# A change to a kernel

A Trainium2 kernel in Tile. Each change is traced through the code before it is run; then its result is given, and at the end why.

## The inputs

From the reference program:

~~~python
D_MODEL = 1024
BATCH = 1
SEQ = 2048
DEPTH = 1
HEAD_DIM = 64
A_HEADS = D_MODEL // 128
B_HEADS = D_MODEL // 256
C_HEADS = D_MODEL // 256
A_DIM = A_HEADS * HEAD_DIM
B_DIM = B_HEADS * HEAD_DIM
C_DIM = C_HEADS * HEAD_DIM
D_MIX = A_DIM + B_DIM + C_DIM
IN_SPLITS = (A_DIM, A_DIM, A_DIM, A_HEADS, 2 * B_DIM, B_DIM, B_HEADS, B_HEADS, B_DIM, C_DIM, C_DIM, C_DIM, C_DIM)
IN_WIDTH = 3 * A_DIM + A_HEADS + 4 * B_DIM + 2 * B_HEADS + 4 * C_DIM
Q_BLOCK = 128
MLSTM_CHUNK = 64
HGRN_CHUNK = 16
MLSTM_CONV = 4
FFN_CONV = 3
D_FF = ((8 * D_MODEL // 3 + 255) // 256) * 256
EPS = 1e-6
kernel_name = "hymba_fox_mlstm_hgrn2_trunk"
_drawn_inputs = setup_inputs
def setup_inputs(seed: int = 0) -> dict:
    key = jax.random.key(seed)
    ks = jax.random.split(key, 16)
    f32 = jnp.float32
    nrm = lambda k, shape, s: jax.random.normal(k, shape, f32) * s
    gate_offsets = jnp.concatenate([
        jnp.zeros((3 * A_DIM,), f32), jnp.linspace(1.0, 4.0, A_HEADS, dtype=f32),
        jnp.zeros((3 * B_DIM + B_HEADS,), f32), jnp.linspace(3.0, 6.0, B_HEADS, dtype=f32),
        jnp.zeros((B_DIM + 4 * C_DIM,), f32)])
    return {
        "x": nrm(ks[0], (BATCH, SEQ, D_MODEL), 1.0),
        "lb_logits": nrm(ks[1], (DEPTH, C_DIM), 0.5),
        "norm_mix_g": 1.0 + nrm(ks[2], (DEPTH, D_MODEL), 0.02),
        "w_in": nrm(ks[3], (DEPTH, D_MODEL, IN_WIDTH), D_MODEL ** -0.5),
        "b_in": nrm(ks[4], (DEPTH, IN_WIDTH), 0.02) + gate_offsets,
        "a_q_g": 1.0 + nrm(ks[5], (DEPTH, HEAD_DIM), 0.02),
        "a_k_g": 1.0 + nrm(ks[6], (DEPTH, HEAD_DIM), 0.02),
        "b_conv_w": nrm(ks[7], (DEPTH, MLSTM_CONV, 2 * B_DIM), MLSTM_CONV ** -0.5),
        "out_g": 1.0 + nrm(ks[8], (DEPTH, D_MIX), 0.02),
        "w_out": nrm(ks[9], (DEPTH, D_MIX, D_MODEL), D_MIX ** -0.5),
        "norm_ffn_g": 1.0 + nrm(ks[10], (DEPTH, D_MODEL), 0.02),
        "w_up": nrm(ks[11], (DEPTH, D_MODEL, 2 * D_FF), D_MODEL ** -0.5),
        "ffn_conv_w": nrm(ks[12], (DEPTH, FFN_CONV, 2 * D_FF), FFN_CONV ** -0.5),
        "ffn_conv_b": nrm(ks[13], (DEPTH, 2 * D_FF), 0.02),
        "w_down": nrm(ks[14], (DEPTH, D_FF, D_MODEL), D_FF ** -0.5),
    }
def setup_inputs(seed=0):
    import zlib
    import numpy as np
    out = dict(_drawn_inputs(seed))
    spreads = {}
    factors = {'a_q_g': 5.271, 'a_k_g': 5.204, 'out_g': 4.353, 'norm_ffn_g': 4.767, 'ffn_conv_b': 4.729}
    for name, (base, spread) in spreads.items():
        noise = np.random.default_rng([zlib.crc32(name.encode()), seed]).standard_normal(out[name].shape)
        drawn = base * np.exp(spread * noise) if base else spread * noise
        out[name] = __import__('jax').numpy.asarray(drawn.astype(out[name].dtype))
    for name, factor in factors.items():
        out[name] = (out[name] * factor).astype(out[name].dtype)
    return out
~~~

## The kernel

This version passes the check below. Parts that the changes do not touch are left out, as marked.

~~~python
from contextlib import ExitStack
import numpy as np
import concourse.bass as bass
import concourse.tile as tile
from concourse import mybir
from concourse._compat import with_exitstack
F32 = mybir.dt.float32
F32R = mybir.dt.float32r
BF16 = mybir.dt.bfloat16
U8 = mybir.dt.uint8
I32 = mybir.dt.int32
AF = mybir.ActivationFunctionType
ALU = mybir.AluOpType
AX = mybir.AxisListType
PSUM = bass.MemoryType.PSUM
DRAM = bass.MemoryType.DRAM
P = 128
T = 2048
D = 1024
DT = D // P
HD = 64
AH = 8
BH = 4
CH = 4
DFF = 2816
NP = DFF // P
BLK = 512
NBLK = T // BLK
HALF = 1024
EPS = 1e-6
NEG = -1e30
SB, PVB, PFB, SKEW, VB = 2, 1, 4, 2, 2
RZ, RA = 1.8, 2
LEAD0, LEAD = 6, 20
OFF_AQ, OFF_AK, OFF_AV, OFF_AF = 0, 512, 1024, 1536
OFF_BQK, OFF_BV, OFF_BI, OFF_BF, OFF_BO = 1544, 2056, 2312, 2316, 2320
OFF_CQ, OFF_CF, OFF_CI, OFF_CG = 2576, 2832, 3088, 3344
def shape_consts():
    i = np.arange(P)
    ident = np.eye(P, dtype=np.float32)
    mnat = np.where(i[None, :] > i[:, None], np.float32(NEG), np.float32(0)).astype(np.float32)
    mtr = np.where(i[None, :] < i[:, None], np.float32(NEG), np.float32(0)).astype(np.float32)
    s, t = i[:, None], i[None, :]
    masks = []
    h = 1
    while h < P:
        masks.append((s // (2 * h) == t // (2 * h)) & ((s // h) % 2 == 0) & ((t // h) % 2 == 1))
        h *= 2
    cmask = np.stack(masks, 0).astype(np.float32)
    selm = np.zeros((2 * BH, BH, P), np.float32)
    sel2 = np.zeros((BH, 2, P), np.float32)
    for h in range(BH):
        selm[BH + h, h, :] = 1.0
        sel2[h, h // 2, (h % 2) * HD : (h % 2 + 1) * HD] = 1.0
    return {
        "ident": ident,
        "mnat": mnat,
        "mtr": mtr,
        "cmask": cmask,
        "selm": selm,
        "sel2": sel2,
    }
class K:
    def __init__(self, ctx, tc, a, out):
        self.ctx, self.tc, self.nc, self.a, self.out = ctx, tc, tc.nc, a, out
        self.n = 0
    def nm(self, s):
        self.n += 1
        return f"{s}_{self.n}"
    def t(self, pool, shape, dt=F32, tag=None, bufs=None):
        kw = {} if bufs is None else {"bufs": bufs}
        return pool.tile(list(shape), dt, tag=tag, name=self.nm(tag), **kw)
def rms_scale(k, pool, out, ss, n, epsf, tag):
    nc = k.nc
    shp = list(ss.shape)
    ms = k.t(pool, shp, tag=tag + "m")
    h = k.t(pool, shp, tag=tag + "h")
    u = k.t(pool, shp, tag=tag + "u")
    nc.vector.tensor_scalar(out=ms, in0=ss, scalar1=1.0 / n, scalar2=EPS * epsf, op0=ALU.mult, op1=ALU.add)
    nc.vector.tensor_scalar(out=h, in0=ms, scalar1=-0.5, scalar2=None, op0=ALU.mult)
    nc.vector.tensor_scalar(
        out=out.bitcast(I32), in0=ms.bitcast(I32), scalar1=-0.5, scalar2=float(0x5F3759DF), op0=ALU.mult, op1=ALU.add
    )
    for _ in range(3):
        nc.vector.tensor_tensor(u, out, out, op=ALU.mult)
        nc.vector.tensor_tensor(u, u, h, op=ALU.mult)
        nc.vector.scalar_tensor_tensor(out, u, 1.5, out, op0=ALU.add, op1=ALU.mult)
def norm_to_T(k, pool, psum, ptag, x, gb, hi, lo, tok, xn=None):
    nc = k.nc
    ss = k.t(pool, [P, 1], tag="nss")
    if xn is None:
        xn = k.t(pool, [P, D], tag="xn")
        junk = xn
    else:
        junk = k.t(pool, [P, D], BF16, tag="z", bufs=3)
    nc.scalar.activation(junk, x, AF.Square, accum_out=ss)
    rstd = k.t(pool, [P, 1], tag="nrs")
    rms_scale(k, pool, rstd, ss, D, 1.0, "n")
    nc.vector.scalar_tensor_tensor(xn, x, rstd, gb, op0=ALU.mult, op1=ALU.mult)
    for q in range(2):
        ps = k.t(psum, [P, 4, P], tag=ptag, bufs=2)
        for j in range(4):
            dt = 4 * q + j
            nc.tensor.transpose(ps[:, j, :], xn[:, dt * P : (dt + 1) * P], k.ident)
        h = hi[:, 4 * q : 4 * q + 4, tok : tok + P]
        nc.scalar.activation(h, ps, AF.Copy)
        nc.vector.tensor_tensor(lo[:, 4 * q : 4 * q + 4, tok : tok + P], ps, h.bitcast(F32), op=ALU.subtract)
def load_split(k, wp, src, tag="w", n=2):
    nc = k.nc
    width = src.shape[1]
    hi = k.t(wp, [P, DT, width], F32R, tag=tag + "hi")
    lo = k.t(wp, [P, DT, width], F32R, tag=tag + "lo")
    for q in range(0, DT, n):
        raw = k.t(wp, [P, n, width], tag=tag + "raw")
        nc.sync.dma_start(raw, src[q * P : (q + n) * P, :].rearrange("(dt p) c -> p dt c", p=P))
        h = hi[:, q : q + n, :]
        nc.scalar.activation(h, raw, AF.Copy)
        nc.gpsimd.tensor_tensor(lo[:, q : q + n, :], raw, h.bitcast(F32), op=ALU.subtract)
    return hi, lo
def mm3(nc, out, lhs, rhs, n, lsl, rsl):
    for i in range(n):
        for j, (a, b) in enumerate(((0, 0), (0, 1), (1, 0))):
            nc.tensor.matmul(out, lsl(lhs[a], i), rsl(rhs[b], i), start=(i == 0 and j == 0), stop=(i == n - 1 and j == 2))
def z_norm(k, hf, pz, wp, psum, spare=()):
    hts = []
    for b in range(2):
        hi = k.t(pz, [P, DT, BLK], F32R, tag="hhi")
        lo = k.t(pz, [P, DT, BLK], F32R, tag="hlo")
        for tt in range(4):
            t0 = hf * HALF + b * BLK + tt * P
            xp, tag, bufs = ((wp, "wraw", 2), *spare)[(4 * b + tt) % (1 + len(spare))]
            x = k.t(xp, [P, D], tag=tag, bufs=bufs)
            k.nc.sync.dma_start(x, k.a["x"][0, t0 : t0 + P, :])
            norm_to_T(k, pz, psum, "t", x, k.gmix, hi, lo, tt * P, xn=x)
        hts.append((hi, lo))
    return hts
def z_groups(k, hf, hts, pz, wp, psum):
    nc = k.nc
    w_in, b_in = k.a["w_in"][0], k.a["b_in"][0]
    def nat_mm(ps, w, b, tt):
        mm3(nc, ps, hts[b], w, DT, lambda x, i: x[:, i, tt * P : (tt + 1) * P], lambda x, i: x[:, i, :])
    def ct_group(off, dst, r0, c):
        w = load_split(k, wp, w_in[:, off : off + 256], n=4)
        for b in range(2):
            for ct in range(2):
                ps = k.t(psum, [P, BLK], tag="w")
                mm3(nc, ps, w, hts[b], DT, lambda x, i: x[:, i, ct * P : (ct + 1) * P], lambda x, i: x[:, i, :])
                st = k.t(pz, [P, BLK], tag="z", bufs=3)
                nc.scalar.activation(st, ps, AF.Identity, bias=k.col[:, c + ct : c + ct + 1])
                t0 = hf * HALF + b * BLK
                nc.sync.dma_start(dst[r0 + ct * P : r0 + (ct + 1) * P, t0 : t0 + BLK], st)
                yield ct == 1
# ... lines 153 to 230 left out
    for i in order:
        for end in groups[i]:
            yield
            if end:
                break
def qk_norm_T(k, pz, psum, z, kind, g, t0):
    nc = k.nc
    hi = k.t(pz, [P, 2, 2 * P], F32R, tag="h", bufs=3)
# ... lines 239 to 245 left out
    nc.gpsimd.tensor_tensor(z8, z8, rstd.unsqueeze(2).broadcast_to([P, 8, HD]), op=ALU.mult)
    gcol = k.gq if kind == "q" else k.gk
    dhi, dlo = (k.s_qh, k.s_ql) if kind == "q" else (k.s_kh, k.s_kl)
    ps = k.t(psum, [P, 2, 2 * P], tag="t", bufs=2)
# ... lines 250 to 257 left out
    nc.scalar.activation(hi, ps, AF.Copy, scale=gcol)
    nc.vector.scalar_tensor_tensor(lo, ps, gcol, hi.bitcast(F32), op0=ALU.mult, op1=ALU.subtract)
    for dst, src in ((dhi, hi), (dlo, lo)):
# ... lines 261 to 263 left out
def log_sigmoid(k, lf, z):
    nc = k.nc
    n = z.shape[0]
    nc.vector.scalar_tensor_tensor(lf, z, -1.0, z, op0=ALU.mult, op1=ALU.max)
    nc.scalar.activation(lf, lf, AF.Tanh, scale=0.5)
    nc.scalar.activation(lf, lf, AF.Ln, scale=0.5, bias=k.half[0:n])
    nc.vector.scalar_tensor_tensor(lf, z, 0.0, lf, op0=ALU.min, op1=ALU.add)
def gates_a(k, pz, pr, blk):
    nc = k.nc
    A = slice(0, AH)
    def g(n, dt=F32):
        return k.t(pz, [P, BLK], dt, tag=f"g{n}", bufs=1)
    z, lf, cs, fc, fl = g(0), g(1), g(2), g(3, F32R), g(4, F32R)
# ... lines 277 to 285 left out
def gates_b(k, pz, pr, blk):
    nc = k.nc
    G, F = slice(0, 4), slice(32, 36)
    def g(n, dt=F32):
        return k.t(pz, [P, BLK], dt, tag=f"g{n}", bufs=1)
    def ch4(x):
        return x.rearrange("p (c l) -> p c l", l=P)
# ... lines 293 to 325 left out
def phase_b(k, blk, pb, psum):
    nc = k.nc
    t0 = blk * BLK
# ... lines 329 to 372 left out
        cs = slice(c * P, (c + 1) * P)
# ... lines 374 to 390 left out
        ps = [k.t(psum, [P, 2, P], tag="b") for _ in range(2)]
# ... lines 392 to 443 left out
    finish_heads(k, pb, num, r, gate, 1.0, t0, 512)
def finish_heads(k, pb, num, r, gate, epsf, t0, col):
    nc = k.nc
    sq = k.t(pb, [P, 16, HD], tag="p4", bufs=2)
    nc.scalar.activation(sq, num, AF.Square)
    ss = k.t(pb, [P, 16], tag="f_ss")
    nc.vector.tensor_reduce(ss, sq, axis=AX.X, op=ALU.add)
    if r is not None:
        nc.vector.tensor_tensor(ss, ss, r, op=ALU.mult)
        nc.vector.tensor_tensor(ss, ss, r, op=ALU.mult)
    s = k.t(pb, [P, 16], tag="f_s")
    rms_scale(k, pb, s, ss, HD, epsf, "f")
    if r is not None:
        nc.vector.tensor_tensor(s, s, r, op=ALU.mult)
    nc.vector.tensor_tensor(sq, num, s.unsqueeze(2).broadcast_to([P, 16, HD]), op=ALU.mult)
    nc.gpsimd.tensor_tensor(sq, sq, gate.rearrange("p c (h d) -> p (c h) d", d=HD), op=ALU.mult)
    nc.sync.dma_start(
        k.s_y[t0 // BLK][:, col : col + 256].rearrange("(tt p) c -> p tt c", p=P),
        sq.rearrange("p (c h) d -> p c (h d)", h=4),
    )
def phase_c(k, blk, pb, psum):
    nc = k.nc
    t0 = blk * BLK
    v = k.t(pb, [P, 4, 256], tag="v", bufs=VB)
    nc.sync.dma_start(v, k.s_n[t0 : t0 + BLK, 512:768].rearrange("(tt p) c -> p tt c", p=P))
    oc = k.t(pb, [P, 4, 2, 2, HD], tag="nd")
    for j in range(2):
        zq = k.t(pb, [P, BLK], tag="ld", bufs=2)
        nc.sync.dma_start(zq, k.s_c[j * P : (j + 1) * P, t0 : t0 + BLK])
        th = k.t(pb, [P, BLK], tag="ld", bufs=2)
        nc.sync.dma_start(th, k.s_c[256 + j * P : 256 + (j + 1) * P, t0 : t0 + BLK])
        nc.scalar.activation(th, th, AF.Tanh, scale=0.5)
        kk = k.t(pb, [P, BLK], tag="c", bufs=4)
        nc.vector.tensor_scalar(
            out=kk, in0=th, scalar1=k.lbn[:, j : j + 1], scalar2=k.lbb[:, j : j + 1], op0=ALU.mult, op1=ALU.add
        )
        tot = k.t(pb, [P, BLK], tag="c", bufs=4)
        nc.vector.tensor_scalar(
            out=tot, in0=th, scalar1=k.lbb[:, j : j + 1], scalar2=k.lba[:, j : j + 1], op0=ALU.mult, op1=ALU.add
        )
        q = k.t(pb, [P, BLK], tag="c", bufs=4)
        nc.scalar.activation(q, zq, AF.Tanh, scale=0.5)
        nc.vector.scalar_tensor_tensor(q, q, 1.0, zq, op0=ALU.add, op1=ALU.mult)
        att = [k.t(pb, [P, 4, P], tag="att", bufs=2) for i in range(2)]
        def level(lv):
            for i in range(2):
                r = slice(i * HD, (i + 1) * HD)
                ps = k.t(psum, [P, 4, P], tag="b")
                for c in range(4):
                    cs = slice(c * P, (c + 1) * P)
                    nc.tensor.matmul(ps[:, c, :], kk[r, cs], q[r, cs], start=True, stop=True)
                if lv < 0:
                    nc.vector.tensor_tensor(att[i], ps, k.cdiag.unsqueeze(1).broadcast_to([P, 4, P]), op=ALU.mult)
                else:
                    nc.vector.copy_predicated(att[i], k.cmask[:, lv, :].unsqueeze(1).broadcast_to([P, 4, P]), ps)
        level(-1)
        yield
        nc.vector.tensor_tensor(q, q, tot, op=ALU.mult)
        h, lv = 1, 0
        while h < P:
            level(lv)
            yield
            nb = BLK // (2 * h)
            t2 = tot.rearrange("p (n two) -> p n two", two=2)
            q3 = q.rearrange("p (n two h) -> p n two h", two=2, h=h)
            k3 = kk.rearrange("p (n two h) -> p n two h", two=2, h=h)
            nc.vector.tensor_tensor(
                q3[:, :, 1, :], q3[:, :, 1, :], t2[:, :, 0:1].broadcast_to([P, nb, h]), op=ALU.mult
            )
            nc.vector.tensor_tensor(
                k3[:, :, 0, :], k3[:, :, 0, :], t2[:, :, 1:2].broadcast_to([P, nb, h]), op=ALU.mult
            )
            nt = k.t(pb, [P, nb], tag=f"c_t{1 + lv % 2}")
            nc.vector.tensor_tensor(nt, t2[:, :, 0], t2[:, :, 1], op=ALU.mult)
            tot = nt
            h *= 2
            lv += 1
        for c in range(4):
            yield
            cs = slice(c * P, (c + 1) * P)
            po = [k.t(psum, [P, HD], tag="b") for _ in range(2)]
            for i in range(2):
                vh = v[:, c, (2 * j + i) * HD : (2 * j + i + 1) * HD]
                nc.tensor.matmul(po[i], att[i][:, c, :], vh, start=True, stop=False)
            for i in range(2):
                r = slice(i * HD, (i + 1) * HD)
                nc.tensor.matmul(po[i], q[r, cs], k.cstate[r, j, :], start=False, stop=True)
            for i in range(2):
                nc.scalar.activation(oc[:, c, j, i], po[i], AF.Copy)
            pk = k.t(psum, [P, P], tag="b")
            nc.tensor.transpose(pk, kk[:, cs], k.ident)
            kn = k.t(pb, [P, P], tag="c_kn")
            nc.scalar.activation(kn, pk, AF.Copy)
            pu = k.t(psum, [P, P], tag="b")
            nc.tensor.matmul(pu, kn, v[:, c, j * P : (j + 1) * P], start=True, stop=True)
            for i in range(2):
                r = slice(i * HD, (i + 1) * HD)
                nc.vector.scalar_tensor_tensor(
                    k.cstate[r, j, :],
# ... lines 543 to 548 left out
    gate = k.t(pb, [P, 4, 256], tag="p4", bufs=2)
    for c in range(0, 4, 2):
        gz = k.t(pb, [P, 2, 256], tag="ld", bufs=2)
        gc = gate[:, c : c + 2, :]
        nc.sync.dma_start(gz, k.s_n[t0 + c * P : t0 + (c + 2) * P, 768:1024].rearrange("(tt p) c -> p tt c", p=P))
        nc.scalar.activation(gc, gz, AF.Tanh, scale=0.5)
        nc.vector.scalar_tensor_tensor(gc, gc, 1.0, gz, op0=ALU.add, op1=ALU.mult)
    nc.gpsimd.tensor_tensor(gate, gate, k.gbc[:, 256:512].unsqueeze(1).broadcast_to([P, 4, 256]), op=ALU.mult)
    finish_heads(k, pb, oc.rearrange("p c j i d -> p (c j i) d"), None, gate, 4.0, t0, 768)
def att_prep(k, h, pa, psum, st):
    nc = k.nc
    r = slice(h * HD, (h + 1) * HD)
    QA, KA, QB, KB = (k.t(pa, [P, T], F32R, tag=t) for t in ("QA", "KA", "QB", "KB"))
    V = k.t(pa, [P, 16, 130], F32R, tag="V")
    st.update(QA=QA, KA=KA, QB=QB, KB=KB, V=V, h=h, o=None)
    def ld(dst, src):
        nc.sync.dma_start(dst.bitcast(F32), src)
    ld(QB[0:64], k.s_qh[r])
    ld(KB[0:64], k.s_kh[r])
    ld(QB[64:66], k.s_one[0:2])
    ld(KB[64:66], k.s_fc[h])
    ld(KB[66:67], k.s_one[2:3])
    ld(QA[0:64], k.s_qh[r])
    ld(QA[64:128], k.s_ql[r])
    ld(KA[0:64], k.s_kl[r])
    ld(KA[64:128], k.s_kh[r])
    ld(V, k.s_v[:, h, :].rearrange("(jt p) c -> p jt c", p=P))
    for qb in range(4):
        mx = k.t(pa, [P, 4, 4], tag="mx")
        if qb < 3:
            nc.vector.memset(mx, NEG)
        for i in range(4):
            q0 = qb * BLK + i * P
            for kb in range(qb + 1):
                last = kb == qb
                n = P * (i + 1) if last else BLK
                nn = max(n, 256)
                ps = k.t(psum, [P, BLK], tag="m", bufs=2)
                nc.tensor.matmul(
                    ps[:, 0:nn], QB[0:66, q0 : q0 + P], KB[0:66, kb * BLK : kb * BLK + nn], start=True, stop=not last
                )
                if last:
                    nc.tensor.matmul(ps[:, n - P : n], k.identb, k.mnat, start=False, stop=True)
                nc.vector.tensor_reduce(mx[:, i, kb : kb + 1], ps[:, 0:n], axis=AX.X, op=ALU.max)
                if i < 3 or not last:
                    yield
        m4 = k.t(pa, [P, 4], tag="m4")
        nc.vector.tensor_reduce(m4, mx, axis=AX.X, op=ALU.max)
        pm = k.t(psum, [4, P], tag="m", bufs=2)
        nc.tensor.transpose(pm, m4, k.ident)
        mr = k.t(pa, [4, P], F32R, tag="mr")
        nc.vector.tensor_copy(mr, pm)
        nc.sync.dma_start(
            QB[66:67, qb * BLK : (qb + 1) * BLK].bitcast(F32).rearrange("o (i q) -> o i q", q=P), mr.bitcast(F32)
        )
        yield
def att_scores(k, st, pa, psum, qb, j):
    nc = k.nc
    QA, KA, QB, KB = (st[x] for x in ("QA", "KA", "QB", "KB"))
    js = slice(j * P, (j + 1) * P)
    d = max(j - 4 * qb, 0)
    c0 = min(d * P, 256)
    q0 = d * P
    qs = slice(qb * BLK + c0, (qb + 1) * BLK)
    ps = k.t(psum, [P, BLK], tag="s", bufs=SB)
    nc.tensor.matmul(ps[:, c0:], KB[0:67, js], QB[0:67, qs], start=True, stop=False)
    nc.tensor.matmul(ps[:, c0:], KA[:, js], QA[:, qs], start=False, stop=j < 4 * qb)
    if j >= 4 * qb:
        nc.tensor.matmul(ps[:, q0 : q0 + P], k.identb, k.mtr, start=False, stop=d < 3)
        if d == 3:
            nc.tensor.matmul(ps[:, c0:q0], k.identb, k.allneg, start=False, stop=True)
    pf = k.t(pa, [P, BLK], tag="pf", bufs=PFB)
    nc.scalar.activation(pf[:, c0:], ps[:, c0:], AF.Exp)
    ph = k.t(pa, [P, BLK], F32R, tag="ph", bufs=PFB)
    if j % 2:
        nc.vector.tensor_copy(ph[:, c0:], pf[:, c0:])
    else:
        nc.scalar.activation(ph[:, c0:], pf[:, c0:], AF.Copy)
    pl = k.t(pa, [P, BLK], F32R, tag="pl", bufs=PFB)
    eng = nc.vector if j % 3 == 2 else nc.gpsimd
    eng.tensor_tensor(pl[:, c0:], pf[:, c0:], ph[:, c0:].bitcast(F32), op=ALU.subtract)
    return c0, ph, pl
def att_values(k, st, pa, psum, qb, j, c0, ph, pl):
    nc = k.nc
    V = st["V"]
    if j == 0:
        st["po"] = k.t(psum, [65, BLK], tag="pv", bufs=PVB)
        if qb == 0:
            st["o"] = k.t(pa, [P, 16, 65], tag="ao")
    po, o = st["po"], st["o"]
    nj = 4 * qb + 4
    nc.tensor.matmul(po[:, c0:], V[:, j, 0:65], ph[:, c0:], start=j == 0, stop=False)
    nc.tensor.matmul(po[0:64, c0:], V[:, j, 65:129], ph[:, c0:], start=False, stop=False)
    nc.tensor.matmul(po[:, c0:], V[:, j, 0:65], pl[:, c0:], start=False, stop=j == nj - 1)
    if j < nj - 1:
        return
    oT = k.t(pa, [65, BLK], tag="oT", bufs=1)
    nc.scalar.activation(oT, po, AF.Copy)
    pt = k.t(psum, [P, 4, 65], tag="m", bufs=2)
    for tt in range(4):
        nc.tensor.transpose(pt[:, tt, :], oT[:, tt * P : (tt + 1) * P], k.ident[0:65, 0:65])
    nc.vector.tensor_copy(o[:, 4 * qb : 4 * qb + 4, :], pt)
    if st["h"] == AH - 1:
        att_finish(k, st["h"], pa, o, 4 * qb, 4)
    elif qb == 3:
        att_finish(k, st["h"], pa, o, 0, 16)
def att_finish(k, h, pa, o, t0, n):
    nc = k.nc
    o = o[:, t0 : t0 + n, :]
    r = slice(h * HD, (h + 1) * HD)
    num = o[:, :, 0:64]
    rl = k.t(pa, [P, n], tag="rl")
    nc.vector.reciprocal(rl, o[:, :, 64])
    sq = k.t(pa, [P, n, HD], tag="asq", bufs=1)
    nc.scalar.activation(sq, num, AF.Square)
    ss = k.t(pa, [P, n], tag="ass")
    nc.vector.tensor_reduce(ss, sq, axis=AX.X, op=ALU.add)
    nc.vector.tensor_tensor(ss, ss, rl, op=ALU.mult)
    nc.vector.tensor_tensor(ss, ss, rl, op=ALU.mult)
    s = k.t(pa, [P, n], tag="as")
    rms_scale(k, pa, s, ss, HD, 1.0, "a")
    nc.vector.tensor_tensor(s, s, rl, op=ALU.mult)
    nc.vector.tensor_tensor(sq, num, s.unsqueeze(2).broadcast_to([P, n, HD]), op=ALU.mult)
    nc.gpsimd.tensor_tensor(sq, sq, k.ga[:, r].unsqueeze(1).broadcast_to([P, n, HD]), op=ALU.mult)
    for i in range(0, n, 4):
        nc.sync.dma_start(
            k.s_y[(t0 + i) // 4][:, h * HD : (h + 1) * HD].rearrange("(tt p) d -> p tt d", p=P), sq[:, i : i + 4, :]
        )
def attention(k, pa, psum):
    sts = [{} for _ in range(AH)]
    def preps():
        for h in range(AH):
            yield from att_prep(k, h, pa, psum, sts[h])
    prep = preps()
    for _ in range(LEAD0):
        next(prep)
        yield
    lead, pend = LEAD0, []
    for st in sts:
        for qb in range(4):
            for j in range(4 * qb + 4):
                pend.append((st, pa, psum, qb, j, *att_scores(k, st, pa, psum, qb, j)))
                if len(pend) > SKEW:
                    att_values(k, *pend.pop(0))
                for _ in range(2 if lead < LEAD else 1):
                    next(prep, None)
                    lead += 1
                lead -= 1
                yield
    for x in pend:
        att_values(k, *x)
    yield
def w_out_load(k, pw):
    nc = k.nc
    whi = k.t(pw, [P, DT, D], F32R, tag="wohi")
    wlo = k.t(pw, [P, DT, D], F32R, tag="wolo")
    for ct in range(DT):
        raw = k.t(pw, [P, D], tag="woraw")
        nc.sync.dma_start(raw, k.a["w_out"][0, ct * P : (ct + 1) * P, :])
        nc.scalar.activation(whi[:, ct, :], raw, AF.Copy)
        nc.gpsimd.tensor_tensor(wlo[:, ct, :], raw, whi[:, ct, :].bitcast(F32), op=ALU.subtract)
    return whi, wlo
def phase_out(k, w, po, psum):
    nc, a = k.nc, k.a
    order = list(range(8, 16)) + list(range(8))
    def load(i):
        y = k.t(po, [P, D], tag="yin")
        nc.sync.dma_start(y, k.s_y[i // 4][i % 4 * P : (i % 4 + 1) * P, :])
        nc.sync.dma_start(k.x2[:, i % 8, :], a["x"][0, i * P : (i + 1) * P, :])
        yh = k.t(po, [P, DT, P], F32R, tag="yh")
        yl = k.t(po, [P, DT, P], F32R, tag="yl")
        for q in range(2):
            ps = k.t(psum, [P, 4, P], tag="ty")
            for j in range(4):
                ct = 4 * q + j
                nc.tensor.transpose(ps[:, j, :], y[:, ct * P : (ct + 1) * P], k.ident)
            qs = slice(4 * q, 4 * q + 4)
            nc.scalar.activation(yh[:, qs, :], ps, AF.Copy)
            nc.vector.tensor_tensor(yl[:, qs, :], ps, yh[:, qs, :].bitcast(F32), op=ALU.subtract)
        return yh, yl
    def norm(i):
        j = i % 8
        norm_to_T(k, po, psum, "tn", k.x2[:, j, :], k.gffn, k.h2hi, k.h2lo, j * P)
        if i >= 8:
            ts = slice(j * P, (j + 1) * P)
            nc.sync.dma_start(k.s_x2[ts, :], k.x2[:, j, :])
            nc.sync.dma_start(k.s_hh[:, :, ts], k.h2hi[:, :, ts].bitcast(F32))
            nc.sync.dma_start(k.s_hl[:, :, ts], k.h2lo[:, :, ts].bitcast(F32))
    y = load(order[0])
    for n, i in enumerate(order):
        ynext = load(order[n + 1]) if n + 1 < len(order) else None
        x2 = k.x2[:, i % 8, :]
        for m in range(2):
            ps = k.t(psum, [P, BLK], tag="w", bufs=4)
            ns = slice(m * BLK, (m + 1) * BLK)
            mm3(nc, ps, y, w, DT, lambda v, c: v[:, c, :], lambda v, c: v[:, c, ns])
            nc.vector.tensor_tensor(x2[:, ns], ps, x2[:, ns], op=ALU.add)
        if n > 0:
            norm(order[n - 1])
        y = ynext
    norm(order[-1])
def ffn_half(k, hf, wp, gp, psum):
    nc, a = k.nc, k.a
    w_up, w_down = a["w_up"][0], a["w_down"][0]
    GRP = 2
    def up_tile(ct):
        w = load_split(k, wp, w_up[:, ct * P : (ct + 1) * P], tag="u", n=4)
        ps = k.t(psum, [P, HALF], tag="u")
        for n in range(2):
            ns = slice(n * BLK, (n + 1) * BLK)
            for dt in range(DT):
                for j, (x, y) in enumerate(((w[0], k.h2hi), (w[0], k.h2lo), (w[1], k.h2hi))):
                    nc.tensor.matmul(
                        ps[:, ns], x[:, dt, :], y[:, dt, ns], start=(dt == 0 and j == 0), stop=(dt == DT - 1 and j == 2)
                    )
        def cw(j):
            return k.fcol[:, j, ct : ct + 1]
        u = k.t(gp, [P, HALF], tag="u")
        nc.scalar.activation(u, ps, AF.Identity, scale=cw(2), bias=cw(3))
        nc.vector.scalar_tensor_tensor(u[:, 1:], ps[:, :-1], cw(1), u[:, 1:], op0=ALU.mult, op1=ALU.add)
        nc.vector.scalar_tensor_tensor(u[:, 2:], ps[:, :-2], cw(0), u[:, 2:], op0=ALU.mult, op1=ALU.add)
        if hf == 0:
            nc.scalar.activation(k.halo[:, ct, :], ps[:, HALF - 2 :], AF.Copy)
        else:
            ha = k.halo[:, ct, :]
            nc.vector.scalar_tensor_tensor(u[:, 0:2], ha, cw(0), u[:, 0:2], op0=ALU.mult, op1=ALU.add)
            nc.vector.scalar_tensor_tensor(u[:, 0:1], ha[:, 1:2], cw(1), u[:, 0:1], op0=ALU.mult, op1=ALU.add)
        return u
    def pair(p):
        ug = up_tile(p)
        nc.scalar.activation(ug, ug, AF.Silu)
        uu = up_tile(NP + p)
        nc.vector.tensor_tensor(uu, ug, uu, op=ALU.mult)
        gh = k.t(gp, [P, HALF], F32R, tag="gh")
        gl = k.t(gp, [P, HALF], F32R, tag="gl")
        nc.scalar.activation(gh, uu, AF.Copy)
        nc.gpsimd.tensor_tensor(gl, uu, gh.bitcast(F32), op=ALU.subtract)
        raw = k.t(wp, [P, D], tag="draw", bufs=1)
        nc.sync.dma_start(raw, w_down[p * P : (p + 1) * P, :])
        dh = k.t(wp, [P, D], F32R, tag="dh")
        dl = k.t(wp, [P, D], F32R, tag="dl")
        nc.scalar.activation(dh, raw, AF.Copy)
        nc.vector.tensor_tensor(dl, raw, dh.bitcast(F32), op=ALU.subtract)
        return gh, gl, dh, dl
    def down(group, last):
        for i in range(8):
            ts = slice(i * P, (i + 1) * P)
            ps = k.t(psum, [P, D], tag="d")
            for m, (gh, gl, dh, dl) in enumerate(group):
                for j, (x, y) in enumerate(((gh, dh), (gh, dl), (gl, dh))):
                    for n in range(2):
                        ns = slice(n * BLK, (n + 1) * BLK)
                        nc.tensor.matmul(
                            ps[:, ns], x[:, ts], y[:, ns], start=(m == 0 and j == 0), stop=(m == len(group) - 1 and j == 2)
                        )
            nc.vector.tensor_tensor(k.x2[:, i, :], k.x2[:, i, :], ps, op=ALU.add)
            if last:
                t0 = hf * HALF + i * P
                nc.sync.dma_start(k.out[0, t0 : t0 + P, :], k.x2[:, i, :])
    pend, group = None, []
    for p in range(NP):
        group.append(pair(p))
        if pend is not None:
            down(pend, False)
            pend = None
        if len(group) == GRP:
            pend, group = group, []
    down(pend, True)
def tile_trunk(tc, a, out, stop=None):
    with ExitStack() as ctx:
        _trunk(ctx, tc, a, out, stop)
def merge(main, side, rate):
    due = 0.0
    for _ in main:
        due += rate
        while due >= 1.0:
            due -= 1.0
            if next(side, side) is side:
                break
def _trunk(ctx, tc, a, out, stop):
    nc = tc.nc
    k = K(ctx, tc, a, out)
    def pool(stack, name, bufs, **kw):
        if kw.get("space") is not DRAM:
            kw["reuse_waits"] = "tile"
        return stack.enter_context(tc.tile_pool(name=name, bufs=bufs, **kw))
    dp = pool(ctx, "scratch", 1, space=DRAM)
    for name, shape in (
        ("s_qh", [512, T]),
        ("s_ql", [512, T]),
        ("s_kh", [512, T]),
        ("s_kl", [512, T]),
        ("s_v", [T, AH, 130]),
        ("s_fc", [AH, 2, T]),
        ("s_bqk", [512, T]),
        ("s_c", [512, T]),
        ("s_n", [T, 1024]),
        ("s_rows", [NBLK, P, BLK]),
        ("s_x2", [HALF, 1024]),
        ("s_hh", [P, DT, HALF]),
        ("s_hl", [P, DT, HALF]),
        ("s_one", [3, T]),
    ):
        setattr(k, name, dp.tile(shape, F32, tag=name, name=name))
    k.s_y = [dp.tile([BLK, 1024], F32, tag=f"s_y{b}", name=f"s_y{b}") for b in range(NBLK)]
    cp = pool(ctx, "const", 1)
    k.ident = cp.tile([P, P], F32, tag="ident", name="ident")
    nc.sync.dma_start(k.ident, a["ident"])
    k.halo = cp.tile([P, 2 * NP, 2], F32, tag="halo", name="halo")
    k.fcol = cp.tile([P, 4, 2 * NP], F32, tag="fcol", name="fcol")
    with ExitStack() as mix:
        cm = pool(mix, "cmix", 1)
        def mconst(name, shape, dt=F32, src=None):
            t = cm.tile(list(shape), dt, tag=name, name=name)
            if src is not None:
                nc.gpsimd.dma_start(t, src)
            return t
        bc = ExitStack()
        pb = pool(bc, "bc", 1, side="right")
        psb = pool(bc, "psb", 3, space=PSUM, side="right")
        with ExitStack() as zs:
            pz = pool(zs, "z", 2)
            wp = pool(zs, "w", 2)
            psw = pool(zs, "psw", 3, space=PSUM)
            k.gmix = pz.tile([P, D], F32, tag="gmix", name="gmix", bufs=1)
            nc.sync.dma_start(k.gmix, a["norm_mix_g"][0:1, :].broadcast_to([P, D]))
            hts = z_norm(k, 0, pz, wp, psw, ((pb, "v", VB), (pb, "p4", 2)))
            consts(k, a, cp, mconst, pz, psw, cm)
            for _ in z_groups(k, 0, hts, pz, wp, psw):
                pass
            hts = z_norm(k, 1, pz, wp, psw)
            merge(z_groups(k, 1, hts, pz, wp, psw), mixers(k, (0, 1), pb, psb), RZ)
        with ExitStack() as at:
            pa = pool(at, "att", 2)
            psa = pool(at, "psa", SB, space=PSUM)
            k.ga = pa.tile([P, 512], F32, tag="ga", name="ga", bufs=1)
            nc.sync.dma_start(k.ga, a["out_g"][0:1, 0:512].broadcast_to([P, 512]))
            att = attention(k, pa, psa)
            for n, _ in enumerate(mixers(k, (2, 3), pb, psb)):
                for _ in range(RA):
                    next(att, None)
            bc.close()
            wo = ExitStack()
            w = w_out_load(k, pool(wo, "wo", 1, side="right"))
            for _ in att:
                pass
    fx = pool(ctx, "ffnx", 1)
    k.gffn = fx.tile([P, D], F32, tag="gffn", name="gffn")
    nc.sync.dma_start(k.gffn, a["norm_ffn_g"][0:1, :].broadcast_to([P, D]))
    k.x2 = fx.tile([P, 8, D], F32, tag="x2", name="x2")
    k.h2hi = fx.tile([P, DT, HALF], F32R, tag="h2hi", name="h2hi")
    k.h2lo = fx.tile([P, DT, HALF], F32R, tag="h2lo", name="h2lo")
    with ExitStack() as os_:
        po = pool(os_, "po", 2)
        pso = pool(os_, "pso", 2, space=PSUM)
        phase_out(k, w, po, pso)
    wo.close()
    with ExitStack() as fs:
        wp = pool(fs, "fw", 3)
        gp = pool(fs, "fg", 3)
        psf = pool(fs, "psf", 2, space=PSUM)
        for hf in range(2):
            if hf == 1:
                for dt in range(DT):
                    nc.sync.dma_start(k.h2hi[:, dt, :].bitcast(F32), k.s_hh[:, dt, :])
                    nc.sync.dma_start(k.h2lo[:, dt, :].bitcast(F32), k.s_hl[:, dt, :])
                for i in range(8):
                    nc.sync.dma_start(k.x2[:, i, :], k.s_x2[i * P : (i + 1) * P, :])
            ffn_half(k, hf, wp, gp, psf)
def mixers(k, blks, pb, psum):
    for b in blks:
        yield from phase_b(k, b, pb, psum)
        yield from phase_c(k, b, pb, psum)
def consts(k, a, cp, mconst, pz, psum, cm):
    nc = k.nc
    def cast(dst, src):
        raw = cm.tile([P, P], F32, tag="craw", name=k.nm("craw"))
        nc.gpsimd.dma_start(raw, src)
        nc.vector.tensor_copy(dst, raw)
    k.identb = mconst("identb", [P, P], BF16)
    k.mnat = mconst("mnat", [P, P], BF16)
    k.mtr = mconst("mtr", [P, P], BF16)
    k.allneg = mconst("allneg", [P, P], BF16)
    k.cmask = mconst("cmask", [P, 7, P], U8)
    nc.vector.tensor_copy(k.identb, k.ident)
    cast(k.mnat, a["mnat"])
    cast(k.mtr, a["mtr"])
    nc.vector.memset(k.allneg, NEG)
    for i in range(7):
        cast(k.cmask[:, i, :], a["cmask"][i])
    k.cdiag = k.ident
    k.selm = mconst("selm", [2 * BH, BH, P], F32, a["selm"])
    k.sel2 = mconst("sel2", [BH, 2, P], F32, a["sel2"])
    k.gbc = mconst("gbc", [P, 512], F32, a["out_g"][0:1, 512:1024].broadcast_to([P, 512]))
    nc.vector.tensor_scalar(out=k.gbc, in0=k.gbc, scalar1=0.5, scalar2=None, op0=ALU.mult)
    k.half = mconst("half", [P, 1])
    nc.vector.memset(k.half, 0.5)
    sc = mconst("scan", [36, BLK])
    k.scan1 = k.scanc = sc
    for r, v in ((2, -1.0), (1, 1.0), (0, 1.0)):
        nc.vector.memset(sc, v)
        for b in range(NBLK):
            nc.gpsimd.dma_start(k.s_one[r : r + 1, b * BLK : (b + 1) * BLK], sc[0:1])
    nc.vector.memset(sc.rearrange("p (c l) -> p c l", l=P)[32:36, :, 0:1], 0.0)
    k.carry = mconst("carry", [AH, 3])
    nc.vector.memset(k.carry, 0.0)
    nc.vector.memset(k.carry[:, 2:3], NEG)
    k.bstate = mconst("bstate", [P, 2, 65])
    nc.vector.memset(k.bstate, 0.0)
    k.cstate = mconst("cstate", [P, 2, HD])
    nc.vector.memset(k.cstate, 0.0)
    b_in = a["b_in"][0]
    pk = k.t(pz, [28, P], tag="pk", bufs=1)
    def row(r, src):
        nc.gpsimd.dma_start(pk[r : r + src.shape[0] // P, :], src.rearrange("(c p) -> c p", p=P))
    row(0, b_in[OFF_BQK : OFF_BQK + 512])
    row(4, b_in[OFF_CQ : OFF_CQ + 512])
# ... lines 966 to 968 left out
    for r, g in ((26, a["a_q_g"]), (27, a["a_k_g"])):
        for i in range(2):
            nc.gpsimd.dma_start(pk[r : r + 1, i * HD : (i + 1) * HD], g)
    k.col = mconst("col", [P, 28])
    ps = k.t(psum, [P, 28], tag="t", bufs=2)
    nc.tensor.transpose(ps, pk, k.ident[0:28, 0:28])
# ... lines 975 to 978 left out
    for i, src in enumerate((a["ffn_conv_w"][0, 0], a["ffn_conv_w"][0, 1], a["ffn_conv_w"][0, 2], a["ffn_conv_b"][0])):
        fr = k.t(pz, [2 * NP, P], tag="fr", bufs=1)
        nc.gpsimd.dma_start(fr, src.rearrange("(c p) -> c p", p=P))
        ps = k.t(psum, [P, 2 * NP], tag="t", bufs=2)
# ... lines 983 to 996 left out
_INS = [
# ... lines 998 to 1000 left out
def kernel(**inputs):
# ... lines 1002 to 1004 left out
    src = {n: np.ascontiguousarray(inputs[n]) for n in _INS}
    src.update(shape_consts())
    arrays, a = {}, {}
    for n, v in src.items():
        arrays[f"in_{n}_dram"] = v
        a[n] = nc.dram_tensor(f"in_{n}_dram", v.shape, mybir.dt.from_np(v.dtype), kind="ExternalInput").ap()
    out = nc.dram_tensor("out_0_dram", (1, T, D), F32, kind="ExternalOutput").ap()
# ... lines 1012 to 1016 left out
~~~

## The check

Each version is built for the chip and then run in the instruction-level simulator with its race detector on. The run must end, and the outputs must be finite and agree with the reference within bounds. A version can fail by a data race, a semaphore race, a deadlock, NaN or inf, wrong values, a read of memory that it has not written, or a refusal by the build. The simulator fills memory that was never written with NaN and refuses most reads of bytes that still belong to an earlier tile. Tile gives a tile its slot at its first write; tiles of one tag take their slots in the order in which the code first writes them, while other ready work may be reordered; a deadlock over slots is found when the kernel is built.

## Change 1, to the kernel above

~~~diff
--- before.py
+++ after.py
@@ -30,8 +30,9 @@
 EPS = 1e-6
 NEG = -1e30
 SB, PVB, PFB, SKEW, VB = 2, 1, 4, 2, 2
-RZ, RA = 1.8, 2
+RZ, RA = 0.6, 2
 LEAD0, LEAD = 6, 20
+PHM, PLM = 3, 5
 OFF_AQ, OFF_AK, OFF_AV, OFF_AF = 0, 512, 1024, 1536
 OFF_BQK, OFF_BV, OFF_BI, OFF_BF, OFF_BO = 1544, 2056, 2312, 2316, 2320
 OFF_CQ, OFF_CF, OFF_CI, OFF_CG = 2576, 2832, 3088, 3344
@@ -44,9 +45,10 @@
     masks = []
     h = 1
     while h < P:
-        masks.append((s // (2 * h) == t // (2 * h)) & ((s // h) % 2 == 0) & ((t // h) % 2 == 1))
+        m = (s // (2 * h) == t // (2 * h)) & ((s // h) % 2 == 0)
+        masks.append(m[:, (i // h) % 2 == 1])
         h *= 2
-    cmask = np.stack(masks, 0).astype(np.float32)
+    cmask = np.concatenate(masks, 1).astype(np.float32)
     selm = np.zeros((2 * BH, BH, P), np.float32)
     sel2 = np.zeros((BH, 2, P), np.float32)
     for h in range(BH):
@@ -485,18 +487,32 @@
         nc.scalar.activation(q, zq, AF.Tanh, scale=0.5)
         nc.vector.scalar_tensor_tensor(q, q, 1.0, zq, op0=ALU.add, op1=ALU.mult)
         att = [k.t(pb, [P, 4, P], tag="att", bufs=2) for i in range(2)]
-        def level(lv):
+        def diagonal():
             for i in range(2):
                 r = slice(i * HD, (i + 1) * HD)
                 ps = k.t(psum, [P, 4, P], tag="b")
                 for c in range(4):
                     cs = slice(c * P, (c + 1) * P)
                     nc.tensor.matmul(ps[:, c, :], kk[r, cs], q[r, cs], start=True, stop=True)
-                if lv < 0:
-                    nc.vector.tensor_tensor(att[i], ps, k.cdiag.unsqueeze(1).broadcast_to([P, 4, P]), op=ALU.mult)
-                else:
-                    nc.vector.copy_predicated(att[i], k.cmask[:, lv, :].unsqueeze(1).broadcast_to([P, 4, P]), ps)
-        level(-1)
+                nc.vector.tensor_tensor(att[i], ps, k.ident.unsqueeze(1).broadcast_to([P, 4, P]), op=ALU.mult)
+        def level(lv):
+            h = 1 << lv
+            def second(x):
+                return x.rearrange("p (n two h) -> p n two h", two=2, h=h)[:, :, 1, :]
+            for i in range(2):
+                r = slice(i * HD, (i + 1) * HD)
+                ps = k.t(psum, [P, 4, HD], tag="b")
+                for c in range(4):
+                    cs = slice(c * P, (c + 1) * P)
+                    nc.tensor.matmul(
+                        ps[:, c, :].rearrange("p (n h) -> p n h", h=h), kk[r, cs], second(q[r, cs]), start=True, stop=True
+                    )
+                nc.vector.copy_predicated(
+                    att[i].rearrange("p c (n two h) -> p c n two h", two=2, h=h)[:, :, :, 1, :],
+                    k.cmask[:, lv, :].rearrange("p (n h) -> p n h", h=h).unsqueeze(1).broadcast_to([P, 4, HD // h, h]),
+                    ps.rearrange("p c (n h) -> p c n h", h=h),
+                )
+        diagonal()
         yield
         nc.vector.tensor_tensor(q, q, tot, op=ALU.mult)
         h, lv = 1, 0
@@ -558,8 +574,9 @@
 def att_prep(k, h, pa, psum, st):
     nc = k.nc
     r = slice(h * HD, (h + 1) * HD)
-    QA, KA, QB, KB = (k.t(pa, [P, T], F32R, tag=t) for t in ("QA", "KA", "QB", "KB"))
-    V = k.t(pa, [P, 16, 130], F32R, tag="V")
+    ph = k.pah[h % 2]
+    QA, KA, QB, KB = (k.t(ph, [P, T], F32R, tag=t) for t in ("QA", "KA", "QB", "KB"))
+    V = k.t(ph, [P, 16, 130], F32R, tag="V")
     st.update(QA=QA, KA=KA, QB=QB, KB=KB, V=V, h=h, o=None)
     def ld(dst, src):
         nc.sync.dma_start(dst.bitcast(F32), src)
@@ -620,12 +637,12 @@
     pf = k.t(pa, [P, BLK], tag="pf", bufs=PFB)
     nc.scalar.activation(pf[:, c0:], ps[:, c0:], AF.Exp)
     ph = k.t(pa, [P, BLK], F32R, tag="ph", bufs=PFB)
-    if j % 2:
+    if j % PHM == PHM - 1:
         nc.vector.tensor_copy(ph[:, c0:], pf[:, c0:])
     else:
         nc.scalar.activation(ph[:, c0:], pf[:, c0:], AF.Copy)
     pl = k.t(pa, [P, BLK], F32R, tag="pl", bufs=PFB)
-    eng = nc.vector if j % 3 == 2 else nc.gpsimd
+    eng = nc.vector if j % PLM == PLM - 1 else nc.gpsimd
     eng.tensor_tensor(pl[:, c0:], pf[:, c0:], ph[:, c0:].bitcast(F32), op=ALU.subtract)
     return c0, ph, pl
 def att_values(k, st, pa, psum, qb, j, c0, ph, pl):
@@ -708,17 +725,17 @@
         nc.scalar.activation(whi[:, ct, :], raw, AF.Copy)
         nc.gpsimd.tensor_tensor(wlo[:, ct, :], raw, whi[:, ct, :].bitcast(F32), op=ALU.subtract)
     return whi, wlo
-def phase_out(k, w, po, psum):
+def phase_out(k, w, py, psy, po, psum):
     nc, a = k.nc, k.a
     order = list(range(8, 16)) + list(range(8))
     def load(i):
-        y = k.t(po, [P, D], tag="yin")
+        y = k.t(py, [P, D], tag="yin")
         nc.sync.dma_start(y, k.s_y[i // 4][i % 4 * P : (i % 4 + 1) * P, :])
-        nc.sync.dma_start(k.x2[:, i % 8, :], a["x"][0, i * P : (i + 1) * P, :])
-        yh = k.t(po, [P, DT, P], F32R, tag="yh")
-        yl = k.t(po, [P, DT, P], F32R, tag="yl")
+        nc.sync.dma_start(k.x2[i % 8], a["x"][0, i * P : (i + 1) * P, :])
+        yh = k.t(py, [P, DT, P], F32R, tag="yh")
+        yl = k.t(py, [P, DT, P], F32R, tag="yl")
         for q in range(2):
-            ps = k.t(psum, [P, 4, P], tag="ty")
+            ps = k.t((psy, psum)[q], [P, 4, P], tag="ty", bufs=1)
             for j in range(4):
                 ct = 4 * q + j
                 nc.tensor.transpose(ps[:, j, :], y[:, ct * P : (ct + 1) * P], k.ident)
@@ -728,18 +745,18 @@
         return yh, yl
     def norm(i):
         j = i % 8
-        norm_to_T(k, po, psum, "tn", k.x2[:, j, :], k.gffn, k.h2hi, k.h2lo, j * P)
+        norm_to_T(k, po, psum, "tn", k.x2[j], k.gffn, k.h2hi, k.h2lo, j * P)
         if i >= 8:
             ts = slice(j * P, (j + 1) * P)
-            nc.sync.dma_start(k.s_x2[ts, :], k.x2[:, j, :])
+            nc.sync.dma_start(k.s_x2[ts, :], k.x2[j])
             nc.sync.dma_start(k.s_hh[:, :, ts], k.h2hi[:, :, ts].bitcast(F32))
             nc.sync.dma_start(k.s_hl[:, :, ts], k.h2lo[:, :, ts].bitcast(F32))
     y = load(order[0])
     for n, i in enumerate(order):
         ynext = load(order[n + 1]) if n + 1 < len(order) else None
-        x2 = k.x2[:, i % 8, :]
+        x2 = k.x2[i % 8]
         for m in range(2):
-            ps = k.t(psum, [P, BLK], tag="w", bufs=4)
+            ps = k.t((psy, psum)[n % 2], [P, BLK], tag="w", bufs=2)
             ns = slice(m * BLK, (m + 1) * BLK)
             mm3(nc, ps, y, w, DT, lambda v, c: v[:, c, :], lambda v, c: v[:, c, ns])
             nc.vector.tensor_tensor(x2[:, ns], ps, x2[:, ns], op=ALU.add)
@@ -801,10 +818,10 @@
                         nc.tensor.matmul(
                             ps[:, ns], x[:, ts], y[:, ns], start=(m == 0 and j == 0), stop=(m == len(group) - 1 and j == 2)
                         )
-            nc.vector.tensor_tensor(k.x2[:, i, :], k.x2[:, i, :], ps, op=ALU.add)
+            nc.vector.tensor_tensor(k.x2[i], k.x2[i], ps, op=ALU.add)
             if last:
                 t0 = hf * HALF + i * P
-                nc.sync.dma_start(k.out[0, t0 : t0 + P, :], k.x2[:, i, :])
+                nc.sync.dma_start(k.out[0, t0 : t0 + P, :], k.x2[i])
     pend, group = None, []
     for p in range(NP):
         group.append(pair(p))
@@ -880,6 +897,7 @@
             merge(z_groups(k, 1, hts, pz, wp, psw), mixers(k, (0, 1), pb, psb), RZ)
         with ExitStack() as at:
             pa = pool(at, "att", 2)
+            k.pah = [pool(at, f"att{i}", 1) for i in (1, 0)][::-1]
             psa = pool(at, "psa", SB, space=PSUM)
             k.ga = pa.tile([P, 512], F32, tag="ga", name="ga", bufs=1)
             nc.sync.dma_start(k.ga, a["out_g"][0:1, 0:512].broadcast_to([P, 512]))
@@ -892,16 +910,18 @@
             w = w_out_load(k, pool(wo, "wo", 1, side="right"))
             for _ in att:
                 pass
+    py = pool(wo, "y", 2, side="right")
+    psy = pool(wo, "psy", 1, space=PSUM, side="right")
     fx = pool(ctx, "ffnx", 1)
     k.gffn = fx.tile([P, D], F32, tag="gffn", name="gffn")
     nc.sync.dma_start(k.gffn, a["norm_ffn_g"][0:1, :].broadcast_to([P, D]))
-    k.x2 = fx.tile([P, 8, D], F32, tag="x2", name="x2")
+    k.x2 = [fx.tile([P, D], F32, tag=f"x2_{i}", name=f"x2_{i}") for i in range(8)]
     k.h2hi = fx.tile([P, DT, HALF], F32R, tag="h2hi", name="h2hi")
     k.h2lo = fx.tile([P, DT, HALF], F32R, tag="h2lo", name="h2lo")
     with ExitStack() as os_:
         po = pool(os_, "po", 2)
         pso = pool(os_, "pso", 2, space=PSUM)
-        phase_out(k, w, po, pso)
+        phase_out(k, w, py, psy, po, pso)
     wo.close()
     with ExitStack() as fs:
         wp = pool(fs, "fw", 3)
@@ -913,7 +933,7 @@
                     nc.sync.dma_start(k.h2hi[:, dt, :].bitcast(F32), k.s_hh[:, dt, :])
                     nc.sync.dma_start(k.h2lo[:, dt, :].bitcast(F32), k.s_hl[:, dt, :])
                 for i in range(8):
-                    nc.sync.dma_start(k.x2[:, i, :], k.s_x2[i * P : (i + 1) * P, :])
+                    nc.sync.dma_start(k.x2[i], k.s_x2[i * P : (i + 1) * P, :])
             ffn_half(k, hf, wp, gp, psf)
 def mixers(k, blks, pb, psum):
     for b in blks:
@@ -922,21 +942,20 @@
 def consts(k, a, cp, mconst, pz, psum, cm):
     nc = k.nc
     def cast(dst, src):
-        raw = cm.tile([P, P], F32, tag="craw", name=k.nm("craw"))
+        raw = cm.tile([P, P], F32, tag="craw", name=k.nm("craw"))[:, 0 : src.shape[1]]
         nc.gpsimd.dma_start(raw, src)
         nc.vector.tensor_copy(dst, raw)
     k.identb = mconst("identb", [P, P], BF16)
     k.mnat = mconst("mnat", [P, P], BF16)
     k.mtr = mconst("mtr", [P, P], BF16)
     k.allneg = mconst("allneg", [P, P], BF16)
-    k.cmask = mconst("cmask", [P, 7, P], U8)
+    k.cmask = mconst("cmask", [P, 7, HD], U8)
     nc.vector.tensor_copy(k.identb, k.ident)
     cast(k.mnat, a["mnat"])
     cast(k.mtr, a["mtr"])
     nc.vector.memset(k.allneg, NEG)
     for i in range(7):
-        cast(k.cmask[:, i, :], a["cmask"][i])
-    k.cdiag = k.ident
+        cast(k.cmask[:, i, :], a["cmask"][:, i * HD : (i + 1) * HD])
     k.selm = mconst("selm", [2 * BH, BH, P], F32, a["selm"])
     k.sel2 = mconst("sel2", [BH, 2, P], F32, a["sel2"])
     k.gbc = mconst("gbc", [P, 512], F32, a["out_g"][0:1, 512:1024].broadcast_to([P, 512]))
~~~

### Trace

1. The diff, in order.
- Constants: `RZ` goes from 1.8 to 0.6; `PHM, PLM = 3, 5` are new.
- `shape_consts`: each mask keeps only 64 columns, and `cmask` becomes [128, 448].
- `phase_c`: the diagonal is split off. `level` uses a [P, 4, HD] PSUM tile of tag "b", second-half columns of `q`, and a strided `copy_predicated`.
- `att_prep`: QA, KA, QB, KB and V move to `k.pah[h % 2]`, two pools of one buffer each.
- `att_scores`: the engine choices for `ph` and `pl` change.
- `phase_out`: yin, yh and yl go to `py`; PSUM tags "ty" and "w" are split over `psy` and `psum`.
- `k.x2` becomes eight tiles, in `phase_out`, `down` and the reload.
- `_trunk`: pools att1 and att0, y and psy.
- `consts`: `craw` is sliced, `cmask` is [P, 7, HD] and `cdiag` is gone.

2. Does the packed mask keep its column order? `m` is [128, 128], and `m[:, (i // h) % 2 == 1]` keeps ascending t.
- h=1: t = 1, 3, ..., 127.
- h=8: t = 8..15, 24..31, and so on.
- h=64: t = 64..127.
Each gives 64 columns in (n h) order. Seven of them along axis 1 give 448. The loads slice 0:64, ..., 384:448. In `cast`, `src.shape[1]` is 64 for these and 128 for mnat and mtr. The DMA writes exactly the slice that `tensor_copy` reads, so no unwritten byte of `craw` is touched.

3. Does `level` write the same elements as before?
- lv=0: `second(q[r, cs])` is [64, 64, 1] with step 2, and the output is 64 columns.
- lv=3, h=8: 8 runs of 8.
- lv=6, h=64: one run of 64 from column 64.
Output view, moving operand and mask all have shape (64/h, h). The `att` view picks `two` = 1, the only columns where the old mask was nonzero. The stationary `kk[r, cs]` is [64, 128], so all 128 output partitions are written. Values match the old ones.

4. PSUM bits in `level`: four `start=True` matmuls share one bank. `first_mm` clears bits and not data, as the Trainium skill's PSUM page says, and each group is a single matmul. Column ranges c*64..c*64+63 are disjoint. The tile is 1 KiB, inside one bank, and the "b" slots are already sized for a 2 KiB tile.

5. Is the `copy_predicated` operand legal? For h=8 the `att` view has free dims (128, 4), (16, 8), (1, 8): three free dims. The source is contiguous; the mask is a zero-step dim over 64 contiguous bytes. An operand is encoded as step and count pairs with the partition count held apart, and none needs more than three pairs here. Only one tensor input is in PSUM. The output is fp32 in SBUF. The instruction's own pattern limit is not stated by the Trainium skill, so a small doubt is left.

6. Does anything still name `cdiag`? The printed use was in `level`; it is now `k.ident`, [P, P] fp32, written by DMA before `consts`. `diagonal()` fills all 128 columns of `att[i]` before any level overwrites a part. Hidden lines of `phase_b` cannot be checked for that name.

7. Does `RZ = 0.6` still run all of `mixers(k, (0, 1), ...)`? `merge` has no drain after `for _ in main`, so steps given = floor(0.6 × main yields). Leftover steps would be lost, and `k.s_y[1][:, 512:1024]` would stay unwritten.
- Side: `phase_c` yields per j once after the diagonal, 7 times in the levels and 4 times in the chunks, so 12; 24 per block and 48 for two blocks, plus `phase_b`'s hidden yields and anything in lines 543 to 548.
- Main: a `ct_group` yields 2 × 2 = 4 times. The transposed widths 512 + 512 give four groups, 16 yields. The natural columns (three of 512, four of 256) make ten 256-wide groups, and with one yield per token tile that is 10 × 8 = 80. The gate groups add a few, so about 100.
- 0.6 × 100 = 60 steps against 48 plus `phase_b`. With one yield per chunk in `phase_b` (4 per block) the side is 56 and fits; with more, or with natural groups yielding per pair of tiles, it does not.
`z_groups` and `phase_b` are partly left out, so this cannot be settled from the printed lines. It stays the chief open risk.

8. Attention pools. The list opens att1, then att0, and `[::-1]` gives `pah[0]` = att0. Heads 0, 2, 4, 6 rotate in att0's single slots and odd heads in att1's. Head 2's loads need head 0's last readers, the same distance as two buffers gave. Bytes: 4 × 8192 + 8320 = 41088 per pool, twice, as before. For its QA, KA, QB, KB and V slots, prep of head 2 can wait only on instructions of head 0, which do not depend on head 2. No cycle follows.

9. `att_scores`: j % 3 == 2 puts `ph` on VectorE, otherwise ScalarE; j % 5 == 4 puts `pl` on VectorE, otherwise GpSimd. All operands are in SBUF, so GpSimd never meets PSUM. Both paths write the same range `c0:`.

10. `phase_out` PSUM. psy holds "ty" × 1 and "w" × 2 = 3 banks. pso holds "ty" × 1, "tn" × 2 and "w" × 2 = 5 banks. The total is 8, exactly all. psb was closed by `bc.close()` and psa by the end of `at`, so both are gone before psy opens.

11. Slot order in `phase_out`. n=0: load(8), load(9), then two "w" tiles from psy. n=1: load(10), two "w" tiles from pso, norm(8). n=2: psy's "w" slots wait on n=0's VectorE adds, which need only finished matmuls and the x2 load. yh and yl have two slots; load(10) waits on n=0's matmuls, issued earlier. n=15 loads nothing. No wait points forward.

12. SBUF at that point: wo 32768 + 32768 + 4096 = 69632; y 2 × 3 × 4096 = 24576; ffnx 4096 + 8 × 4096 + 2 × 32768 = 102400; po 2 × 4096 plus small columns; const 1568. The sum is 206368 bytes plus under 2 KiB, against about 212992. It fits, and the bytes only moved between pools. y and wo are both on the right, and `wo.close()` unwinds psy, y, wo after `os_` has closed.

13. `k.x2` reuse. load(0) is issued at n=7 and writes `k.x2[0]`. norm(8) and the `s_x2` store were issued at n=1 and read the same tile, so the write is ordered after them. After the last trip: norm(7) reads `k.x2[7]`. In `_trunk`, hf=1 reloads each tile after its output DMA read it; the dependency is per tile.

14. Weighing. Layout, masks, banks, space and slot order all close. The riskiest new access is the strided `copy_predicated`, closed for values by the `two` = 1 view against `m[:, (i // h) % 2 == 1]`. The undrained `merge` at 0.6 could leave `s_y[1]` unwritten, a read of unwritten memory if it occurs. The estimate of about 100 main yields leaves room for a modest `phase_b`, and a rate that spreads the mixers over the whole projection fits it. The forecast is a pass, with that reservation.

Verdict before the run: it passes the check (chance of passing: 64 in 100).

### Result

The version produced NaN or inf.

~~~text
NonfiniteError: s_y0_71 has 32768 nan elements, 25%
~~~

## Trying a fix

Step 7 found it: at `RZ` 0.6 the undrained `merge` drops leftover mixer steps. The 32768 NaN are 128 × 256, 25% of one [128, 1024] `yin` read, so one mixer's columns of `s_y0` were unwritten, likely `phase_c`'s; `s_y[1]` is lost too.

~~~diff
--- before.py
+++ after.py
@@ -843,4 +843,6 @@
             if next(side, side) is side:
                 break
+    for _ in side:
+        pass
 def _trunk(ctx, tc, a, out, stop):
     nc = tc.nc
~~~

The drain finishes both mixers for blocks 0 and 1 at any rate, before the `z` pools close. Those blocks read only columns of half 0, projected earlier, and `pb` and `psb` stay open; if `side` already ended, the loop does nothing. No slot, bank or byte is added. Loads 8 to 15 of `s_y[2]` and `s_y[3]` come first in `order` and raised nothing, which supports the new `level`. Wrong values hidden behind the NaN remain the risk. Chance of passing: 89 in 100.

The patched version passed the check.

The pass confirms that draining `side` supplies the missing stores and that no second fault that this check can see was hidden; the patched version was not run on a chip. The share of 25% settles the mixer that the try called likely: `phase_c` starts only when `phase_b` has ended, so a stop inside `phase_b` would have left 512 of the 1024 columns unwritten, not 256. The patch cures the fault and keeps `RZ` at 0.6. Leftover steps lose their interleaving with `z_groups`; the loop over `mixers(k, (2, 3), pb, psb)` could take them instead. That `phase_b` reads only half 0 was a guess at left-out lines.

## Why change 1 failed

The deciding rule comes from the code: an abandoned generator emits nothing past its last reached yield, and `finish_heads` stands after the last printed yield of `phase_c`. Before the change only the rate of 1.8 protected these lines.

A chip would be harmed too (not run): it would read stale DRAM there, and blocks 2 and 3 would start from a `k.cstate` without the untraced updates.

The trace in hindsight. Step 7 found the right place, the missing drain and the unwritten `s_y`, and called it unsettled. Step 14 let the guess of "about 100" main yields against 56 outweigh it and said that the rate fits. The message refutes the pair: a stop before the end of block 0 means at most `phase_b`'s yields plus 24 steps, if lines 543 to 548 hold no yield. With the assumed 4 that is 28, so `main` could yield at most 48 times.

The printed code offered a test that was not made. The passing `RZ = 1.8` stood over the same undrained `merge`. Had both guesses been right, it would have supplied 180 steps for 56. Cutting it to a third needs threefold slack that no printed line shows, and change 1 added no drain. Step 7 also overlooked that the last `finish_heads` needs one `next` beyond the last yield. The loss also reached further back than the `s_y[1]` that it named, into `s_y[0]`. The 24 printed yields of `phase_c` per block and the SBUF sum of step 12 recount correctly.

To carry over. When a change lowers the rate at which a side generator is interleaved, or alters the number of yields on either side, look for the line that exhausts it afterwards. Without one, the main loop must supply enough steps to exhaust it; otherwise every store after its last reached yield is missing. Treat a guessed count of steps as no protection.
